# A change to a kernel

A Trainium2 kernel in Tile. Each change is traced through the code before it is run; then its result is given, and at the end why.

## The inputs

From the reference program:

~~~python
D_MODEL = 1024
BATCH = 1
SEQ = 512
DEPTH = 1
CTX_LEN = 256
GRID_W = 64
N_MOD = 6
ADA_SCALE = 0.5
LN_EPS = 1e-5
DN_ALPHA = (2 * DEPTH) ** 0.25
DN_BETA = (8 * DEPTH) ** -0.25
SSD_HEADS = 8
SSD_HEAD_DIM = 64
SSD_INNER = SSD_HEADS * SSD_HEAD_DIM
SSD_GROUPS = 2
SSD_STATE = 128
SSD_CONV = 3
SSD_CHUNK = 128
SSD_XBC = SSD_INNER + 2 * SSD_GROUPS * SSD_STATE
RWKV_HEADS = 4
RWKV_HEAD_DIM = 64
RWKV_WIDTH = RWKV_HEADS * RWKV_HEAD_DIM
RWKV_DECAY_LORA = 64
RWKV_ICLR_LORA = 64
RWKV_GATE_LORA = 128
RWKV_COLS = 3 * RWKV_WIDTH + 2 * RWKV_DECAY_LORA + 2 * RWKV_ICLR_LORA + RWKV_GATE_LORA
RWKV_LNX_EPS = 64e-5
GLA_HEADS = 4
GLA_KEY_DIM = 32
GLA_VAL_DIM = 64
GLA_K_WIDTH = GLA_HEADS * GLA_KEY_DIM
GLA_V_WIDTH = GLA_HEADS * GLA_VAL_DIM
GLA_GATE_LORA = 16
GLA_GATE_NORMALIZER = 16.0
GLA_CHUNK = 16
MIX_WIDTH = SSD_INNER + RWKV_WIDTH + GLA_V_WIDTH
N_EXPERTS = 64
TOP_K = 8
N_GROUPS = 8
TOPK_GROUPS = 4
EXPERT_DIM = 256
SHARED_DIM = 256
ROUTED_SCALE = 2.5
def setup_inputs(seed=0):
    out = dict(first_inputs(seed))
    for name, value in second_inputs(seed + 1).items():
        if name != "x":
            out[name + "_2"] = value
    return out
def setup_inputs(seed=0):
    import zlib
    import numpy as np
    out = dict(_drawn_inputs(seed))
    spreads = {}
    factors = {'ssd_conv_b': 3.512,
     'ssd_d': 3.195,
     'rwkv_w2': 3.695,
     'rwkv_a0': 6.4,
     'rwkv_kk': 2.67,
     'rwkv_lnx_w': 3.084,
     'rwkv_lnx_b': 4.662,
     'gla_norm_w': 2.88,
     'g_subln_2': 3.53,
     'g_ffn_2': 2.874,
     'g_final_2': 2.796}
    for name, (base, spread) in spreads.items():
        noise = np.random.default_rng([zlib.crc32(name.encode()), seed]).standard_normal(out[name].shape)
        drawn = base * np.exp(spread * noise) if base else spread * noise
        out[name] = jnp.asarray(drawn.astype(out[name].dtype))
    for name, factor in factors.items():
        out[name] = (out[name] * factor).astype(out[name].dtype)
    return out
~~~

## The kernel

This version passes the check below. Parts that the changes do not touch are left out, as marked.

~~~python
import math
from collections import deque
from contextlib import ExitStack
import numpy as np
import concourse.bacc as bacc
import concourse.bass as bass
import concourse.tile as tile
from concourse import mybir
from concourse._compat import with_exitstack
from concourse.bass_utils import run_bass_kernel_spmd
F32 = mybir.dt.float32
F32R = mybir.dt.float32r
# ... lines 13 to 16 left out
OP = mybir.AluOpType
AX = mybir.AxisListType
PSUM = bass.MemoryType.PSUM
DRAM = bass.MemoryType.DRAM
P = 128
D = 1024
KT = D // P
T = 512
TC = 256
TA = T + TC
NT = T // P
NTA = TA // P
NCH = TA // 64
LN_EPS = 1e-5
# ... lines 31 to 34 left out
def bc(ap, n):
    return ap.unsqueeze(len(ap.shape)).to_broadcast(list(ap.shape) + [n])
class Kernel:
# ... lines 38 to 44 left out
    def pool(self, name, bufs=1, space=None, ctx=None, side=None):
# ... lines 46 to 69 left out
    def ln_stats(self, pool, x, eps, tag):
        nc = self.nc
        st = pool.tile([P, 2, 6], F32, tag=tag + "st", name=tag + "st")
# ... lines 73 to 76 left out
        rs = pool.tile([P, 1], F32, tag=tag + "rs", name=tag + "rs")
        self.rstd(rs, mv[:, 1:2], 1.0, eps)
        return mv[:, 0:1], rs
    def consts(self):
# ... lines 81 to 88 left out
        self.identb = cp.tile([P, P], BF16, name="identb")
        nc.vector.tensor_copy(self.identb, self.ident)
        self.identr = cp.tile([P, P], F32R, name="identr")
# ... lines 92 to 124 left out
    def ada_chunk(self, n, wt, m, rows):
        nc = self.nc
        pm = (self.sm if rows == 2 else self.acc)(f"adap{n}")
# ... lines 128 to 132 left out
    def ada_first(self, loaded, chunks):
        nc = self.nc
        for n in chunks:
# ... lines 136 to 139 left out
            pv = pc[:, :8].rearrange("p (j r) -> p r j", r=2)
# ... lines 141 to 145 left out
    def ada_rest(self, chunks, w):
        nc = self.nc
        for n in chunks:
            m = self.ada_chunk(n, *self.ada_load(n, w), 1)
            which, half = n // 2, n % 2
# ... lines 151 to 153 left out
    def make_u(self, rest, prep, each):
        nc, I = self.nc, self.I
        V, G = nc.vector, nc.gpsimd
# ... lines 157 to 159 left out
        with ExitStack() as cx:
# ... lines 161 to 164 left out
            with ExitStack() as c2:
                aw = self.pool("adaw", bufs=2, ctx=c2)
                def load(*ts):
                    for t in ts:
                        src = I["ctx"][0, t * P:(t + 1) * P, :] if t < 2 else I["x"][0, (t - 2) * P:(t - 1) * P, :]
# ... lines 170 to 176 left out
                for t in (2, 3, 4, 5, 0, 1):
                    mu, rs = self.ln_stats(lp, lns[t], LN_EPS, "ln")
                    V.tensor_scalar(lns[t], lns[t], mu, rs, OP.subtract, OP.mult)
                def turn(k):
                    for (t0, n, r) in ((2, 4, 0), (0, 2, 1)):
                        pt = self.sm(f"ut{k}_{t0}")
                        for j in range(n):
                            nc.tensor.transpose(pt[:, j * P:(j + 1) * P], lns[t0 + j][:, k * P:(k + 1) * P], self.ident)
                        w = n * P
                        uf = lp.tile([P, 512], F32, tag="uf", name=f"uf{k}_{t0}", bufs=4)[:, :w]
                        sc, sh = self.sc1[:, r, k:k + 1], self.sh1[:, r, k:k + 1]
                        if n == 4:
                            V.tensor_scalar(uf, pt[:, :w], sc, sh, OP.mult, OP.add)
                        else:
                            nc.scalar.activation(uf, pt[:, :w], AF.Identity, bias=sh, scale=sc)
                        h, l = self.uh[:, k, t0 * P:t0 * P + w], self.ul[:, k, t0 * P:t0 * P + w]
                        nc.scalar.copy(h, uf)
                        (G if n == 2 else V).tensor_tensor(l, uf, h.bitcast(F32), OP.subtract)
                    each(k)
# ... lines 196 to 227 left out
    def toks(self, w, j, n, t, name, out=None):
        h, l = w
        pm = self.acc(name)[:, :n] if out is None else out
# ... lines 231 to 234 left out
    def project(self, cx, cs, rest):
# ... lines 236 to 285 left out
        nc.scalar.activation(self.gdr, self.gdr, AF.Tanh, scale=0.5)
# ... lines 287 to 293 left out
        with ExitStack() as cx:
            xp = self.pool("xp", bufs=2, ctx=cx)
            for g in range(4):
                w = self.wgran(5 + g, f"wx{g}")
                xsT = None
                for m in range(2):
                    j = g * 2 + m
                    if g < 2:
                        if m == 0:
                            xsT = xp.tile([P, 2, TA], F32, tag="xsT", name=f"xsT{g}", bufs=1)
                        dst = xsT[:, m]
                    else:
                        dst = self.bmT[:, m] if g == 2 else self.cmT[:, m]
# ... lines 307 to 342 left out
        nc.scalar.activation(dx, x, AF.Copy, scale=self.omx[:, j:j + 1])
# ... lines 344 to 365 left out
    def to_tok(self, dst, feats, n):
        nc = self.nc
        for t in range(0, n, 2):
            pt = self.sm("tt")
# ... lines 370 to 374 left out
    def ssd(self):
        nc = self.nc
        V, G = nc.vector, nc.gpsimd
        FWD, BWD = [0, 1, 2, 3, 4, 5], [1, 0, 5, 4, 3, 2]
        with ExitStack() as cx:
# ... lines 380 to 391 left out
            pv = pa[:, :96].rearrange("p (d t h) -> p d t h", d=2, t=NTA)
# ... lines 393 to 426 left out
            for t in range(2, NTA):
                xt = t - 2
                ts_, xs_ = slice(t * P, (t + 1) * P), slice(xt * P, (xt + 1) * P)
# ... lines 430 to 433 left out
                for d, tri in ((0, self.triu), (1, self.tril)):
# ... lines 435 to 440 left out
                    S = s2.tile([P, 8, P], F32, tag=f"sc{d}", name=f"sc{d}{t}")
                    for g in range(2):
                        pl = self.sm(f"seg{t}{d}{g}").rearrange("p (h l) -> p h l", l=P)
# ... lines 444 to 460 left out
                for d in range(2):
                    po = self.sm(f"yo{t}{d}")
# ... lines 463 to 471 left out
    def rms_groups(self, pool, dst, y, group, w, tag, gate=None):
# ... lines 473 to 478 left out
        ss = pool.tile([P, g], F32, tag=tag + "s", name=tag + "s")
# ... lines 480 to 487 left out
    def cums(self, pool, src, d, tag):
        nc = self.nc
        L = pool.tile([P, TA], F32, tag=tag + "L", name=tag + "L")
        E = pool.tile([P, TA], F32, tag=tag + "E", name=tag + "E")
        tot = pool.tile([P, NCH], F32, tag=tag + "T", name=tag + "T")
# ... lines 493 to 502 left out
    def gla(self):
        nc = self.nc
        V, G = nc.vector, nc.gpsimd
        FWD, BWD = [0, 1, 2, 3, 4, 5], [1, 0, 5, 4, 3, 2]
        with ExitStack() as cx:
# ... lines 508 to 519 left out
            for d, order in ((0, FWD), (1, BWD)):
# ... lines 521 to 531 left out
                L, E, tot = self.cums(gp, g, d, "gc")
# ... lines 533 to 558 left out
                for t in order:
                    pt = self.sm(f"gkt{d}{t}")[:, :P]
# ... lines 561 to 563 left out
                    st = g2.tile([P, 2, 256], F32, tag="gst", name=f"gsts{d}{t}")
                    for c in ((0, 1) if d == 0 else (1, 0)):
# ... lines 566 to 570 left out
                        if prev is None:
                            S = st[:, c]
                        else:
                            S = gp.tile([P, 256], F32, tag=f"gS{d}", name=f"gS{d}{t}{c}", bufs=11)
                            V.scalar_tensor_tensor(S, prev, dc[:, 2 * t + c:2 * t + c + 1], st[:, c], OP.mult, OP.add)
                        prev = S
            for t in range(2, NTA):
                xt = t - 2
                po = self.sm(f"go{t}")[:, :256].rearrange("p (h v) -> p h v", v=64)
                sc = []
                for d in range(2):
                    kc, qx, qq = qs[d]
                    for h in range(4):
                        hs = slice(h * 32, h * 32 + 32)
                        G.tensor_copy(qcs[d][hs, h], qx[hs, xt * P:(xt + 1) * P])
                    pl = self.sm(f"gsc{t}{d}").rearrange("p (h i) -> p h i", i=P)
                    nc.tensor.matmul(pl, kc[:, xt * P:(xt + 1) * P], qcs[d], start=True, stop=True)
                    S = g2.tile([P, 4, P], F32, tag=f"gs{d}", name=f"gss{t}{d}")
# ... lines 589 to 604 left out
    def rwkv(self):
        nc, I = self.nc, self.I
        V, G = nc.vector, nc.gpsimd
        ORDER = ([0, 1, 2, 3, 4, 5], [1, 0, 5, 4, 3, 2])
        pc = self.pcol
        with ExitStack() as cx:
            rp = self.rp = self.pool("rw", ctx=cx)
            w2 = self.w2 = rp.tile([P, 256], F32, name="w2")
# ... lines 613 to 620 left out
            V.tensor_scalar(self.omka, pc[:, PC["ka"]:PC["ka"] + 2], -1.0, 1.0, OP.mult, OP.add)
# ... lines 622 to 648 left out
            S = []
# ... lines 650 to 672 left out
    def rwkv_first(self, d, t, n):
        nc = self.nc
        V, G = nc.vector, nc.gpsimd
# ... lines 676 to 680 left out
        for X, O, sg_ in ((Q, QA, -1.0), (K, KA, 1.0)):
            for h in range(2):
                hs = slice(h * 64, h * 64 + 64)
# ... lines 684 to 702 left out
        V, G = nc.vector, nc.gpsimd
# ... lines 704 to 717 left out
    def rwkv_prep(self, d, t):
        nc = self.nc
        V, G = nc.vector, nc.gpsimd
# ... lines 721 to 723 left out
        ts_ = slice(t * P, (t + 1) * P)
        isx = t >= 2
        sh = [P, 2, P]
        tile_ = lambda tag, bufs=None: r2.tile(sh, F32, tag=f"{tag}{d}", name=f"{tag}{d}{t}", **({"bufs": bufs} if bufs else {}))
# ... lines 728 to 741 left out
        L, E = tile_("L", 1), tile_("E", 1)
# ... lines 743 to 751 left out
        nc.scalar.activation(dC, tot, AF.Exp, scale=-EC)
        ex = tile_("ex", 1)
        nc.scalar.activation(ex, L, AF.Exp, scale=EC)
        kd = tile_("kd", 1)
        for m in range(2):
            V.tensor_scalar(kd[:, m], a[:, m], pc[:, PC["ka"] + m:PC["ka"] + m + 1], self.omka[:, m:m + 1], OP.mult, OP.add)
# ... lines 758 to 771 left out
        nc.scalar.activation(E, E, AF.Exp, scale=-EC)
# ... lines 773 to 779 left out
    def rwkv_step(self, d, t, n, ready, S):
        nc = self.nc
        V, G = nc.vector, nc.gpsimd
# ... lines 783 to 796 left out
        pt = heads(ps("T0"))
# ... lines 798 to 830 left out
        hv = lambda ap: ap.rearrange("p m (h k) -> p (m h) k", h=2)
# ... lines 832 to 845 left out
        for h in range(2):
            hs = slice(h * 64, h * 64 + 64)
            for m in range(2):
                j = 2 * m + h
                for c in range(2):
                    cs = slice(c * 64, c * 64 + 64)
                    pm, pg = pmg[c][hs, 0, m], pmg[c][hs, 1, m]
# ... lines 853 to 859 left out
            py = ps("py")[:, :256].rearrange("p (m i) -> p m i", m=2)
# ... lines 861 to 878 left out
        for c in ((0, 1) if d == 0 else (1, 0)):
# ... lines 880 to 888 left out
            S = Sn
# ... lines 890 to 892 left out
    def rwkv_out(self, xt, y, ks, g2w, r2):
        nc = self.nc
        V, G = nc.vector, nc.gpsimd
# ... lines 896 to 908 left out
        st = r2.tile([P, 4, 6], F32, tag="gst", name=f"rst{xt}")
# ... lines 910 to 914 left out
        rs = r2.tile([P, 4], F32, tag="grs", name=f"rrs{xt}")
# ... lines 916 to 924 left out
    def transpose_split(self, h, l, srcs):
# ... lines 926 to 929 left out
        for k0 in range(0, KT, per):
            pt = self.sm("tsp")
# ... lines 932 to 934 left out
            pv = pt[:, :per * w].rearrange("p (k t) -> p k t", k=per)
            self.split(h[:, k0:k0 + per], l[:, k0:k0 + per], pv)
    def rowvec(self, pool, name, ap):
        t = pool.tile([P, ap.shape[-1]], F32, name=name)
        self.nc.sync.dma_start(t, ap.to_broadcast([P, ap.shape[-1]]))
        return t
    def normalize(self, pool, dst, src, tag):
        V = self.nc.vector
        mu, rs = self.ln_stats(pool, src, LN_EPS, tag)
        nb = pool.tile([P, 1], F32, tag=tag + "nb", name=tag + "nb")
        V.scalar_tensor_tensor(nb, mu, -1.0, rs, OP.mult, OP.mult)
        self.nc.scalar.activation(dst, src, AF.Identity, bias=nb, scale=rs)
# ... lines 947 to 951 left out
    def granule(self, kind, dt, n, name):
        q = self.free[kind]
        q.append(q.popleft())
        pool, tag = q[-1]
        return pool.tile([P, 2048], dt, tag=tag, name=name + kind, bufs=1)[:, :n]
    def load(self, src, name):
        raw = self.granule("r", F32, src.shape[-1], name)
        self.nc.sync.dma_start(raw, src)
# ... lines 960 to 965 left out
    def gran(self, src, name):
        return self.parts(self.load(src, name))
    def mix_out(self, cx, shared, begin):
        nc, I = self.nc, self.I
        V, G = nc.vector, nc.gpsimd
# ... lines 971 to 988 left out
        rw = r2.tile([P, D], F32, tag="hr", name="rw", bufs=1)[:, :512].rearrange("p (k n) -> p k n", k=KT)
# ... lines 990 to 992 left out
        self.hT = [None] * NT
        def out(t, *gs_):
            for g in gs_:
                gs = slice(g * 256, g * 256 + 256)
                pm = self.acc(f"wo{g}{t}")[:, :256]
                for k in range(KT):
                    c = slice(k * 256, k * 256 + 256)
                    self.mm3(pm, yT[t][0][:, k], yT[t][1][:, k], w[g][0][:, c], w[g][1][:, c], k == 0, k == KT - 1)
                tm = r2.tile([P, 256], F32, tag="mt", name=f"mt{g}{t}")
                V.tensor_tensor(tm, pm, g1b[:, gs], OP.mult)
                V.scalar_tensor_tensor(self.x[:, t, gs], self.x[:, t, gs], ALPHA, tm, OP.mult, OP.add)
        hs = [None] * NT
        def norm(t):
# ... lines 1006 to 1009 left out
            h = hs[t] = r2.tile([P, D], F32, tag="hr", name=f"h{t}", bufs=1)
# ... lines 1011 to 1014 left out
        def turn(t):
            self.hT[t] = [hp.tile([P, KT, P], F32R, tag=f"T{i}{t}", name=f"h{i}{t}") for i in range(2)]
            self.transpose_split(self.hT[t][0], self.hT[t][1], [hs[t]])
            self.route(t, r2, rb, rh, rl)
# ... lines 1019 to 1025 left out
        turn(0)
        norm(1)
        out(3, 1, 2, 3)
        turn(1)
        norm(2)
        shared(0)
        turn(2)
        norm(3)
        shared(1)
        turn(3)
# ... lines 1036 to 1038 left out
    def route(self, t, r2, rb, rh, rl):
        V = self.nc.vector
        E = 64
        pm = self.sm(f"rt{t}")[:, :E]
        for k in range(KT):
            self.mm3(pm, self.hT[t][0][:, k], self.hT[t][1][:, k], rh[:, k], rl[:, k], k == 0, k == KT - 1)
        s = r2.tile([P, E], F32, tag="s", name=f"s{t}")
        sel = r2.tile([P, E], F32, tag="sel", name=f"sel{t}")
        self.nc.scalar.activation(s, pm, AF.Sigmoid)
# ... lines 1048 to 1062 left out
        V.tensor_tensor(sel3, sel3, bc(gm[:, 0], 8), OP.mult)
        V.tensor_tensor(sel3, sel3, bc(gm[:, 1], 8), OP.add)
# ... lines 1065 to 1067 left out
        mask = self.mask[:, t]
        V.tensor_scalar(mask, sel, 1e30, None, OP.is_equal)
        pp = self.sm(f"pl{t}")[:, :E]
        for j in range(t):
            self.nc.tensor.matmul(pp, self.ones, self.mask[:, j], start=(j == 0), stop=False)
        self.nc.tensor.matmul(pp, self.triu, mask, start=(t == 0), stop=True)
        V.tensor_tensor(self.place[:, t], pp, mask, OP.mult)
        wts = r2.tile([P, E], F32, tag="wt", name=f"wts{t}")
        sm = r2.tile([P, 1], F32, tag="sm", name=f"sum{t}")
        V.tensor_tensor(wts, s, mask, OP.mult)
        V.tensor_reduce(sm, wts, AX.X, OP.add)
        V.reciprocal(sm, sm)
        V.tensor_scalar(wts, wts, sm, 2.5, OP.mult, OP.mult)
        for i in range(1, 4):
            part = self.tok[:, t, :, i]
            V.tensor_copy(part, wts)
            if i < 3:
                V.tensor_tensor(wts, wts, part, OP.subtract)
    def select(self, pool, dst, wt, places, toks, name):
# ... lines 1087 to 1095 left out
        nc.vector.tensor_copy(dst, ps[:, :1])
        nc.vector.tensor_reduce(wt, ps[:, 1:], AX.X, OP.add)
    def hidden(self, name, gr, ep, xh, xl):
        nc = self.nc
        pg = self.acc(name + "gu")
        for k in range(KT):
            c = slice(k % 4 * 512, k % 4 * 512 + 512)
            self.mm3(pg, xh[:, k], xl[:, k], gr[k // 4][0][:, c], gr[k // 4][1][:, c], k == 0, k == KT - 1)
        hid = ep.tile([P, 256], F32, tag="hid", name=name + "hid")
        nc.scalar.activation(hid, pg[:, :256], AF.Silu)
        nc.vector.tensor_tensor(hid, hid, pg[:, 256:], OP.mult)
        return hid
    def down(self, name, g2, ep, hid, put):
        nc = self.nc
        h2, l2 = [g.rearrange("p (k n) -> p k n", k=2) for g in g2]
        pt = self.sm(name + "ht")[:, :256].rearrange("p (k t) -> p k t", k=2)
        for k in range(2):
            nc.tensor.transpose(pt[:, k], hid[:, k * P:(k + 1) * P], self.ident)
        th = ep.tile([P, 2, P], F32R, tag="th", name=name + "th")
        tl = ep.tile([P, 2, P], F32R, tag="tl", name=name + "tl")
        self.split(th, tl, pt)
        for half in range(2):
            py = self.acc(name + f"y{half}")
            hs = slice(half * 512, half * 512 + 512)
            for k in range(2):
                self.mm3(py, th[:, k], tl[:, k], h2[:, k, hs], l2[:, k, hs], k == 0, k == 1)
            put(half, py)
# ... lines 1123 to 1129 stand in the diff
            sp = self.pool("slots", ctx=cx)
            self.mask, self.place = [sp.tile([P, NT, E], F32, name=n) for n in ("mask", "place")]
            self.tok = sp.tile([P, NT, E, 4], BF16, name="tok")
            self.tokb = sp.tile([P, NT], BF16, name="tokb")
            self.endr = sp.tile([1, P + 4], BF16, name="endr")
            V.tensor_copy(self.tokb, self.tokf)
            V.tensor_copy(self.endr, self.endf[:1])
            V.tensor_copy(self.tok[:, :, :, 0], self.iotap.unsqueeze(1).to_broadcast([P, NT, E]))
            self.ntot = sp.tile([1, 1], I32, name="ntot")
            self.oe, self.ob = [sp.tile([P, 32], F32, name=n) for n in ("oe", "ob")]
            oei = sp.tile([1, 32], I32, name="oei")
            with ExitStack() as c2:
                self.grans(self.pool("ew", ctx=c2), 2, 5)
                es = self.pool("es", bufs=2, ctx=c2)
                xg = [es.tile([P, D], F32, name="xg0", bufs=1)]
                G.memset(xg[0], 0.0)
                late = []
                def job(name, gr, x, put):
                    hid = self.hidden(name, gr, es, *x)
# ... lines 1149 to 1152 left out
                def find(j):
                    if j >= E + NJ:
                        return
                    idx[j] = [es.tile([P, 1], dt, tag=tag, name=f"{tag}{j}", bufs=5) for dt, tag in ((U32, "idx"), (F32, "wt"))]
                    if j < E:
                        self.select(es, *idx[j], lambda t: self.place[:, t, j:j + 1], lambda t: self.tok[:, t, j], f"sel{j}")
                    else:
                        self.select_job(self.ep, *idx[j], self.oe[:, j - E:j - E + 1], self.ob[:, j - E:j - E + 1], f"sel{j}")
# ... lines 1161 to 1164 left out
                def putter(name, end, scale=None):
                    yo = []
                    def put(half, py):
                        if half == 0:
                            yo.append(es.tile([P, D], F32, tag="yo", name="yo" + name))
                        o = yo[0][:, half * 512:half * 512 + 512]
                        if scale is None:
                            nc.scalar.copy(o, py)
                        else:
                            nc.scalar.activation(o, py, AF.Copy, scale=scale)
                        if half == 1:
                            end(yo[0])
                    return put
                src = lambda w: [w[:, i * 2048:(i + 1) * 2048] for i in range(3)]
                with ExitStack() as c3:
                    sh = []
                    def shared(t):
                        if t is None:
                            w = src(I["sh_pack"])
# ... lines 1184 to 1188 left out
                        job(f"sh{t}", sh, self.hT[t],
# ... lines 1190 to 1193 left out
                xg.append(ep.tile([P, D], F32, name="xg1", bufs=1))
                G.memset(xg[1], 0.0)
                for e in range(E + NJ):
                    if e == 8:
                        with ExitStack() as c3:
                            self.overflow_lists(self.pool("ol", ctx=c3), NJ)
# ... lines 1200 to 1203 left out
                    if e < E:
                        w = I["exp_pack"][e]
                    else:
                        er = nc.values_load(oei[:, e - E:e - E + 1], engines=(mybir.EngineType.SP,), min_val=0, max_val=63)
                        w = I["exp_pack"][bass.ds(er, 1)].rearrange("e p n -> p (e n)")
                    w = src(w)
# ... lines 1210 to 1222 left out
            self.overflow(sp, NJ)
    def select_job(self, pool, dst, wt, oe, ob, name):
        V = self.nc.vector
        E = 64
        one = pool.tile([P, E], F32, tag="one", name=name + "one")
        V.tensor_scalar(one, self.iota[:, :E], oe, None, OP.is_equal)
        pr = pool.tile([P, NT, 3, E], F32, tag="opr", name=name + "pr", bufs=1)
        pj = pool.tile([P, NT], F32, tag="opj", name=name + "pj")
        V.tensor_tensor(pr[:, :, 0], self.place, one.unsqueeze(1).to_broadcast([P, NT, E]), OP.mult)
        V.tensor_reduce(pj, pr[:, :, 0], AX.X, OP.add)
        V.scalar_tensor_tensor(pj, ob.to_broadcast([P, NT]), -float(P), pj, OP.mult, OP.add)
        pk = pool.tile([P, NT, 3], F32, tag="opk", name=name + "pk")
        for t in range(NT):
            V.tensor_tensor(pr[:, t], self.tok[:, t, :, 1:].rearrange("p e a -> p a e"), one.unsqueeze(1).to_broadcast([P, 3, E]), OP.mult)
        V.tensor_reduce(pk, pr, AX.X, OP.add)
# ... lines 1238 to 1240 left out
        self.select(pool, dst, wt, lambda t: pj[:, t:t + 1], lambda t: tk[:, t], name)
    def combine(self, done):
        nc, I = self.nc, self.I
        V, G = nc.vector, nc.gpsimd
        with ExitStack() as cx:
# ... lines 1246 to 1248 left out
            a = [m1.tile([P, D], F32, name=f"cy{t}") for t in range(NT)]
# ... lines 1250 to 1260 left out
    def overflow_lists(self, rp, nj):
        nc = self.nc
        V = nc.vector
        NO = 32
        pc = self.sm("cnt")[:, :64]
        for t in range(NT):
            nc.tensor.matmul(pc, self.ones, self.mask[:, t], start=(t == 0), stop=(t == NT - 1))
# ... lines 1268 to 1275 left out
        for i0 in range(0, NO, 8):
            le = rp.tile([P, 8, 64], F32, tag="le", name=f"le{i0}", bufs=1)
            V.tensor_tensor(le, cb.unsqueeze(1).to_broadcast([P, 8, 64]), bc(self.iota[:, i0:i0 + 8], 64), OP.is_le)
            V.tensor_reduce(self.oe[:, i0:i0 + 8], le, AX.X, OP.add)
            V.tensor_tensor(le, le, nb.unsqueeze(1).to_broadcast([P, 8, 64]), OP.mult)
            V.tensor_reduce(self.ob[:, i0:i0 + 8], le, AX.X, OP.add)
        V.tensor_tensor(self.ob, self.iota[:, :NO], self.ob, OP.subtract)
        V.tensor_scalar(self.ob, self.ob, 1.0, None, OP.add)
    def overflow(self, sp, j0):
        nc, I = self.nc, self.I
        V, G = nc.vector, nc.gpsimd
        ic = sp.tile([P, 1], F32, name="ic")
        V.memset(ic, float(j0))
        n = nc.values_load(self.ntot, min_val=0, max_val=31 - j0)
        with self.tc.For_i(0, n):
            with ExitStack() as cx:
# ... lines 1292 to 1294 left out
                V.tensor_scalar(one, self.iota[:, :32].unsqueeze(1).to_broadcast([P, 2, 32]), ic, None, OP.is_equal)
                ej = op.tile([P, 3], F32, name="oej")
                for i, src in enumerate((self.oe, self.ob)):
                    V.tensor_tensor(one[:, i], one[:, i], src, OP.mult)
                V.tensor_reduce(ej[:, :2], one, AX.X, OP.add)
# ... lines 1300 to 1309 left out
                x = op.tile([P, D], F32, name="oxg")
# ... lines 1311 to 1315 left out
                yo = op.tile([P, D], F32, name="oyo")
                def put(half, py):
                    nc.scalar.activation(yo[:, half * 512:half * 512 + 512], py, AF.Copy, scale=wt)
# ... lines 1319 to 1326 left out
    def norm_T(self, pool, gcol, name, jt, pt_):
        nc = self.nc
        V = nc.vector
        h = pool.tile([P, KT, T], F32R, tag="uh", name=name + "h")
        l = pool.tile([P, KT, T], F32R, tag="ul", name=name + "l")
        def tile_(t):
            ts_ = slice(t * P, (t + 1) * P)
            ss = self.n2.tile([P, 2], F32, tag="ss", name=f"{name}s{t}")
            for k in range(2):
                jk = self.pst(*jt, f"{name}j{t}{k}")
                nc.scalar.activation(jk, self.x[:, t, k * 512:(k + 1) * 512], AF.Square, accum_out=ss[:, k:k + 1])
            V.tensor_tensor(ss[:, :1], ss[:, :1], ss[:, 1:], OP.add)
            self.rstd(ss[:, :1], ss[:, :1], 1.0 / D, RMS_EPS)
            dg = self.n2.tile([P, P], F32, tag="dg", name=f"{name}d{t}")
            V.tensor_scalar(dg, self.ident, ss[:, :1], None, OP.mult)
            for k0 in range(0, KT, 4):
                pt = self.pst(*pt_, f"{name}p{t}{k0}").rearrange("p (k t) -> p k t", k=4)
                for k in range(4):
                    nc.tensor.matmul(pt[:, k], self.x[:, t, (k0 + k) * P:(k0 + k + 1) * P], dg, start=True, stop=True)
                for k in range(4):
                    g = gcol[:, k0 + k:k0 + k + 1]
                    hv, lv = h[:, k0 + k, ts_], l[:, k0 + k, ts_]
                    nc.scalar.activation(hv, pt[:, k], AF.Copy, scale=g)
                    V.scalar_tensor_tensor(lv, pt[:, k], g, hv.bitcast(F32), OP.mult, OP.subtract)
        return h, l, tile_
    def rope(self, dst, src, cs, sn, heads, half):
        V = self.nc.vector
        n = heads * 2 * half
        s4 = src.rearrange("p (h a d) -> p h a d", h=heads, a=2)
        d4 = dst.rearrange("p (h a d) -> p h a d", h=heads, a=2)
        t = self.w2.tile([P, 288], F32, tag="rtmp", name="rtmp")[:, :n].rearrange("p (h a d) -> p h a d", h=heads, a=2)
        sh = [P, heads, half]
        for a in range(2):
            V.tensor_tensor(t[:, :, a], s4[:, :, 1 - a], sn[:, a].unsqueeze(1).to_broadcast(sh), OP.mult)
            V.tensor_tensor(d4[:, :, a], s4[:, :, a], cs.unsqueeze(1).to_broadcast(sh), OP.mult)
        self.nc.gpsimd.tensor_tensor(dst, dst, t.rearrange("p h a d -> p (h a d)"), OP.add)
    def idx_weights(self, l):
        return [self.gran(self.I["w_in_pack"][l, :, k * 1184:(k + 1) * 1184], f"wi{l}x{k}") for k in range(2)]
    def block2(self, start):
        nc, I = self.nc, self.I
        with ExitStack() as cx:
# ... lines 1368 to 1373 left out
            norm = lambda l: self.norm_T(self.u, cols[:, l * 16:l * 16 + 8], f"nm{l}", ("po", 1), ("acc", 3))
# ... lines 1375 to 1377 left out
            for l in range(2):
                with ExitStack() as c2:
                    mh, ml = self.mixer2(l, c2, *nm[:2])
                with ExitStack() as c2:
                    up = self.pool(f"uf{l}", ctx=c2)
                    nf = self.norm_T(up, cols[:, l * 16 + 8:l * 16 + 16], f"nf{l}", ("lg", 2), ("pt", 2))
                    self.out2(l, mh, ml, nf[2])
                    self.dump(f"xm{l}", self.x)
                    if l == 0:
                        nm = norm(1)
                        self.ffn(l, c2, *nf[:2], nm[2])
                    else:
                        self.ffn(l, c2, *nf[:2], self.final(c2))
                self.dump(f"xf{l}", self.x)
    def pst(self, tag, bufs, name):
        return self.ps.tile([P, 512], F32, tag=tag, name=name, bufs=bufs)
    def mixer2(self, l, cx, uh, ul):
        nc, I = self.nc, self.I
        V, G = nc.vector, nc.gpsimd
# ... lines 1397 to 1408 stand in the diff
        sn = rp[:, 128:384].rearrange("p (t a d) -> p t a d", t=NT, a=2)
        csi = rp[:, 384:448].rearrange("p (t d) -> p t d", t=NT)
        sni = rp[:, 448:576].rearrange("p (t a d) -> p t a d", t=NT, a=2)
        lam_init = 0.8 - 0.6 * math.exp(-0.3 * l)
        lv = at.tile([P, 4, 64], F32, name="lv")
        for j, nm in enumerate(("lam_q1_2", "lam_k1_2", "lam_q2_2", "lam_k2_2")):
            nc.sync.dma_start(lv[:, j], I[nm][l:l + 1].to_broadcast([P, 64]))
        lm = at.tile([P, 2], F32, name="lm")
        V.tensor_tensor(lv[:, 0::2], lv[:, 0::2], lv[:, 1::2], OP.mult)
        V.tensor_reduce(lm, lv[:, 0::2], AX.X, OP.add)
        nc.scalar.activation(lm, lm, AF.Exp)
        nlam = at.tile([P, 1], F32, name="nlam")
        V.tensor_tensor(nlam, lm[:, 1:2], lm[:, 0:1], OP.subtract)
        V.tensor_scalar(nlam, nlam, lam_init, None, OP.subtract)
# ... lines 1423 to 1429 stand in the diff
                late.pop(0)()
        def indexer():
            w = self.wx if l == 0 else self.idx_weights(l)
            for t in range(NT):
                ts_ = slice(t * P, (t + 1) * P)
                pm = self.acc(f"pi{t}")[:, :296]
                for k in range(KT):
                    c = slice(k % 4 * 296, k % 4 * 296 + 296)
                    self.mm3(pm, uh[:, k, ts_], ul[:, k, ts_], w[k // 4][0][:, c], w[k // 4][1][:, c], k == 0, k == KT - 1)
# ... lines 1439 to 1445 stand in the diff
                G.tensor_copy(st[:, :8, 2], st[:, :8, 0])
                G.tensor_copy(st[:, 8, 1], st[:, 8, 0])
                V.tensor_tensor(st[:, 8, 2], r3[:, 8], st[:, 8, 0].bitcast(F32), OP.subtract)
                def turn(t=t, st=st, ts_=ts_):
                    for j0, n in ((0, 4), (4, 4), (8, 1)):
                        pt = self.pst("pt", 2, "iT").bitcast(F32R)[:96, :n * P].rearrange("p (m q) -> p m q", m=n)
                        for m in range(n):
                            nc.tensor.transpose(pt[:, m], st[:, j0 + m].rearrange("p a d -> p (a d)"), self.identr)
                        if n == 4:
                            nc.scalar.copy(iqT[:, j0:j0 + 4, ts_], pt)
                        else:
# ... lines 1457 to 1466 stand in the diff
                for k in range(KT):
# ... lines 1468 to 1483 stand in the diff
        sc = [None] * NT
        def score(b):
            n = (b + 1) * P
            bs = slice(b * P, (b + 1) * P)
            sc[b] = s = at.tile([P, T], F32, tag="sc", bufs=3, name=f"sc{b}")[:, :n]
            for j in range(8):
                pd = self.pst("lg", 2, f"ix{b}{j}")[:, :n]
                nc.tensor.matmul(pd, iqT[:, j, bs], ikT[:, :n], start=True, stop=True)
                if j == 0:
                    V.tensor_scalar(s, pd, 0.0, iw[:, b, j:j + 1], OP.max, OP.mult)
                else:
                    r = w2.tile([P, T], F32, tag="lg", name=f"rl{b}{j}", bufs=4)[:, :n]
                    nc.scalar.activation(r, pd, AF.Relu)
                    V.scalar_tensor_tensor(s, r, iw[:, b, j:j + 1], s, OP.mult, OP.add)
            V.memset(s[:64, n - 64:], NEG)
            self.dump(f"isc{l}{b}", s)
        def rounds(b, r0, r1):
            s = sc[b]
            for r_ in range(r0, r1):
                m8 = w2.tile([P, 8], F32, tag="m8", name=f"m8{b}{r_}")
                V.max(m8, s)
                V.match_replace(s, m8, s, PICKED)
# ... lines 1506 to 1520 stand in the diff
            V.tensor_scalar(mxv, mxv, -0.125, None, OP.mult)
            return pl, lg, mxv
        def pv(out, p, v, c0, w, b):
            n = b + 1
            pt = self.pst("pt", 2, "pT")[:, :n * P].rearrange("p (s q) -> p s q", s=n)
            for s in range(n):
                nc.tensor.transpose(pt[:, s], p[:, s * P:(s + 1) * P], self.ident)
            st = w2.tile([P, NT, P], F32, tag="pTs", name="pTs")[:, :n]
# ... lines 1529 to 1607 stand in the diff
        for g, t in [(g, t) for g in (0, 1) for t in range(NT)] + [(g, t) for t in range(NT) for g in (2, 3)]:
            gs_ = slice(g * 256, g * 256 + 256)
            ts_ = slice(t * P, (t + 1) * P)
            if t == 0:
                w[g] = self.gran(self.I["w_out_pack"][l, :, g * 2048:(g + 1) * 2048], f"wo{l}{g}")
            pm = self.acc(f"wo{t}")[:, :256]
            for k in range(KT):
                c = slice(k * 256, k * 256 + 256)
                self.mm3(pm, mh[:, k, ts_], ml[:, k, ts_], w[g][0][:, c], w[g][1][:, c], k == 0, k == KT - 1)
            self.nc.vector.tensor_tensor(self.x[:, t, gs_], self.x[:, t, gs_], pm, OP.add)
            if g == 3:
                done(t)
    def ffn(self, l, cx, uh, ul, done):
        nc, I = self.nc, self.I
        V = nc.vector
        hp = self.pool(f"hid{l}", ctx=cx)
        h2 = self.pool(f"hid2{l}", bufs=2, ctx=cx)
        NF = 11
        for grp in range(2):
            f0 = grp * NF
            hh = hp.tile([P, NF, T], F32R, tag="hh", name=f"hh{grp}")
            hl = hp.tile([P, NF, T], F32R, tag="hl", name=f"hl{grp}")
            for f in range(0, NF, 2):
                nf = min(2, NF - f)
                sl = slice((f0 + f) * 1024, (f0 + f + nf) * 1024)
                wg = self.gran(I["w_gate_pack"][l, :, sl], f"wg{l}{grp}{f}")
                wu = self.gran(I["w_up_pack"][l, :, sl], f"wu{l}{grp}{f}")
                for j in range(nf):
                    ps = []
                    for nm, (wh, wl) in (("g", wg), ("u", wu)):
                        pm = self.acc(f"ff{nm}")
                        for hs in (slice(0, 256), slice(256, 512)) if grp + f == 0 else (slice(0, T),):
                            for k in range(KT):
                                c = slice((j * 8 + k) * P, (j * 8 + k + 1) * P)
                                self.mm3(pm[:, hs], wh[:, c], wl[:, c], uh[:, k, hs], ul[:, k, hs], k == 0, k == KT - 1)
                        ps.append(pm)
# ... lines 1644 to 1647 left out
            for half in range(2):
                hs_ = slice(half * 512, half * 512 + 512)
                pd = [self.pst(tag, bufs, f"dn{t}") for t, (tag, bufs) in enumerate((("lg", 2), ("lg", 2), ("pt", 2), ("pt", 2)))]
                def down(t, f, n, w):
                    ts_ = slice(t * P, (t + 1) * P)
                    for j in range(n):
                        c = slice(j * 512, j * 512 + 512)
                        self.mm3(pd[t], hh[:, f + j, ts_], hl[:, f + j, ts_], w[0][:, c], w[1][:, c], f + j == 0, f + j == NF - 1)
                o = (half * 22 + f0) * 512
                w = [(f, n, self.gran(I["w_down_pack"][l, :, o + f * 512:o + (f + n) * 512], f"wd{l}{grp}{half}{f}"))
# ... lines 1658 to 1660 left out
                for t in range(NT):
# ... lines 1662 to 1664 left out
                    if grp + half == 2:
                        done(t)
    def rms_rows(self, pool, dst, src, g, tag):
        nc = self.nc
        ss = pool.tile([P, 1], F32, tag=tag + "ss", name=tag + "ss")
        nc.scalar.activation(dst, src, AF.Square, accum_out=ss)
        self.rstd(ss, ss, 1.0 / D, RMS_EPS)
        nc.vector.scalar_tensor_tensor(dst, src, ss, g, OP.mult, OP.mult)
    def final(self, cx):
# ... lines 1674 to 1677 left out
        def tile_(t):
            y = p2.tile([P, D], F32, tag="y", name=f"fy{t}")
# ... lines 1680 to 1682 left out
    def mixer(self, c1):
        rest = self.mixer_consts(c1)
        self.mx = self.pool("mx", ctx=c1)
        with ExitStack() as cs:
            with ExitStack() as cx:
                self.up = self.pool("u", ctx=cx)
                self.project(cx, cs, rest)
            with ExitStack() as cx:
                aw = self.pool("adaw2", ctx=cx)
                self.mods = self.dram.tile([4, D], F32, name="mods")
# ... lines 1693 to 1713 left out
PCOLS = [("c", 8), ("c_ctx", 8), ("conv_w", 24), ("conv_b", 8), ("mu", 36), ("w0", 4), ("a0", 4), ("kk", 2),
         ("ka", 2), ("rk", 2), ("gb", 2)]
# ... lines 1716 to 1725 left out
CONSTS = [("ident", P), ("ones", P), ("mhalf", 32), ("lowrow", P), ("negrow", 64), ("triu", P), ("iota", P), ("iota1", P), ("iotap", 1),
# ... lines 1727 to 1730 left out
def const_arrays():
# ... lines 1732 to 1735 left out
    v = {"ident": r == q, "ones": full(1.0, P), "mhalf": full(-0.5, 32), "lowrow": full(q < 64, P), "negrow": full(NEG, 64),
# ... lines 1737 to 1753 left out
def pack(inputs):
    g = {k: np.asarray(inputs[k]) for k in inputs}
    cols = {"c": col(g["c"]), "c_ctx": col(g["c_ctx"]), "conv_w": col(g["ssd_conv_w"][0]), "conv_b": col(g["ssd_conv_b"][0]),
            "mu": col(g["rwkv_mu"][0]), "w0": col(g["rwkv_w0"][0]), "a0": col(g["rwkv_a0"][0]), "kk": col(g["rwkv_kk"][0]),
            "ka": col(g["rwkv_ka"][0]), "rk": col(g["rwkv_rk"][0]), "gb": col(g["gla_gb"][0])}
# ... lines 1759 to 1763 left out
def pack_experts(w1, w3, w2):
# ... lines 1765 to 1767 left out
    b = w2.reshape(e, 2, P, D).transpose(0, 2, 1, 3).reshape(e, P, 2048)
# ... lines 1769 to 1805 left out
    a.update(levels=level_array(), rope=rope_array())
    return a
def kernel(**inputs):
# ... lines 1809 to 1811 left out
    for name, a in layout(d).items():
        arrays[f"in_{name}_dram"] = a
        I[name] = nc.dram_tensor(f"in_{name}_dram", a.shape, mybir.dt.from_np(a.dtype), kind="ExternalInput").ap()
# ... lines 1815 to 1819 left out
~~~

## The check

Each version is built for the chip and then run in the instruction-level simulator with its race detector on. The run must end, and the outputs must be finite and agree with the reference within bounds. A version can fail by a data race, a semaphore race, a deadlock, NaN or inf, wrong values, a read of memory that it has not written, or a refusal by the build. The simulator fills memory that was never written with NaN and refuses most reads of bytes that still belong to an earlier tile. Tile gives a tile its slot at its first write; tiles of one tag take their slots in the order in which the code first writes them, while other ready work may be reordered; a deadlock over slots is found when the kernel is built. The race detector takes semaphore waits and drains, with what follows from them, as order. Queue order serves between TensorE's matmuls and transposes, except in the row-tile case below; on another engine it does not order a compute instruction's write after an earlier compute instruction's read, whatever the distance. It also counts as data races, when nothing orders them, two engines on one PSUM bank and 32-partition quadrant, reads included; two matmuls from different row tiles of one tiling mode into one bank and quadrant; and two Pool instructions in which different Q7 cores both read or both write the same 16 partitions, the cores being counted from each operand's start partition. A wait on an engine's compute instruction covers its earlier compute instructions. Most reads of SBUF or PSUM bytes last written under another tensor's name are refused, padding included.

## Change 1, to the kernel above

~~~diff
--- before.py
+++ after.py
@@ -1123,7 +1123,7 @@
     def moe(self):
         nc, I = self.nc, self.I
         V, G = nc.vector, nc.gpsimd
-        E, NJ = 64, 3
+        E, NJ = 64, 1
         self.hrows = self.dram.tile([T, D], F32, name="hrows")
         self.yrows = self.dram.tile([T, D], F32, name="yrows")
         with ExitStack() as cx:
@@ -1397,12 +1397,11 @@
         at = self.pool(f"at{l}", ctx=cx)
         self.w2 = self.pool(f"w2{l}", bufs=2, ctx=cx)
         w2 = self.w2
-        qA, kA = [at.tile([P, 4, T], F32, name=n) for n in ("qA", "kA")]
-        vA, vB = [at.tile([P, NT, 512], F32, name=n) for n in ("vA", "vB")]
-        iqT = at.tile([96, 8, T], F32R, tag="iq", name="iqT")
+        new_set = lambda name: at.tile([P, 10, T], F32R, tag="set", bufs=2, name=name)
+        iqT = new_set("iqT")[:96, :8]
         ikT = at.tile([96, T], F32R, name="ikT")
         iw = at.tile([P, NT, 8], F32, name="iw")
-        mixA = at.tile([P, NT, 512], F32, name="mixA")
+        mix = at.tile([P, NT, D], F32, name="mix")
         rp = at.tile([P, 576], F32, name="rope")
         nc.sync.dma_start(rp, I["rope"])
         cs = rp[:, 0:128].rearrange("p (t d) -> p t d", t=NT)
@@ -1423,7 +1422,6 @@
         gs = at.tile([P, P], F32, name="gs")
         nc.sync.dma_start(gs, I["g_subln_2"][l:l + 1].to_broadcast([P, P]))
         V.tensor_scalar(gs, gs, 1.0 - lam_init, None, OP.mult)
-        SEG = {"qa": qA, "ka": kA, "va": vA, "vb": vB}
         late = []
         def catch_up():
             while late:
@@ -1439,7 +1437,7 @@
                 r = w2.tile([P, 288], F32, tag="ri", name=f"ri{t}")
                 self.rope(r, pm[:, :288], csi[:, t], sni[:, t], 9, 16)
                 nc.scalar.activation(iw[:, t], pm[:, 288:296], AF.Copy, scale=1 / 16.0)
-                st = w2.tile([P, 9, 3, 32], F32R, tag="rs", name=f"rs{t}", bufs=1)
+                st = w2.tile([P, 864], F32R, tag="st", name=f"rs{t}").rearrange("p (h a d) -> p h a d", h=9, a=3)
                 r3 = r.rearrange("p (h d) -> p h d", h=9)
                 nc.scalar.copy(st[:, :, 0], r3)
                 V.tensor_tensor(st[:, :8, 1], r3[:, :8], st[:, :8, 0].bitcast(F32), OP.subtract)
@@ -1457,10 +1455,15 @@
                             nc.scalar.copy(ikT[:, ts_], pt[:, 0])
                 catch_up()
                 late.append(turn)
+        sets, vals = {}, {}
         def project(what, half):
             o = 2368 + ("qa", "ka", "va", "qb", "kb", "vb").index(what) * 4096 + half * 2048
             wh, wl = self.gran(I["w_in_pack"][l, :, o:o + 2048], f"wi{l}{what}{half}")
-            dst = SEG[what]
+            key = what[1] + str(half)
+            if what[0] == "q":
+                sets[key] = new_set("set" + key)
+            elif what[0] == "v":
+                vals[key] = at.tile([P, NT, 256], F32, tag="v", bufs=2, name="v" + key)
             for t in range(NT):
                 ts_ = slice(t * P, (t + 1) * P)
                 pm = self.acc(f"pj{what}{t}")[:, :256]
@@ -1468,16 +1471,29 @@
                     c = slice(k * 256, k * 256 + 256)
                     self.mm3(pm, uh[:, k, ts_], ul[:, k, ts_], wh[:, c], wl[:, c], k == 0, k == KT - 1)
                 if what[0] == "v":
-                    nc.scalar.copy(dst[:, t, half * 256:half * 256 + 256], pm)
+                    nc.scalar.copy(vals[key][:, t], pm)
                     catch_up()
                     continue
                 r = w2.tile([P, 256], F32, tag="rq", name=f"rq{what}{t}")
                 self.rope(r, pm, cs[:, t], sn[:, t], 4, 32)
-                def turn(r=r, ts_=ts_):
-                    pt = self.pst("pt", 2, "hT")[:, :256].rearrange("p (m q) -> p m q", m=2)
-                    for m in range(2):
-                        nc.tensor.transpose(pt[:, m], r[:, m * P:(m + 1) * P], self.ident)
-                    nc.scalar.copy(dst[:, half * 2:half * 2 + 2, ts_], pt)
+                st = w2.tile([P, 864], F32R, tag="st", name=f"st{what}{t}")[:, :768].rearrange("p (j d) -> p j d", j=6)
+                if what[0] == "q":
+                    r3 = r.rearrange("p (j d) -> p j d", j=4)
+                    nc.scalar.copy(st[:, :4, :64], r3)
+                    G.tensor_copy(st[:, :4, 64:], st[:, :4, :64])
+                    V.tensor_tensor(st[:, 4:].rearrange("p a (e d) -> p (a e) d", e=2), r3, st[:, :4, :64].bitcast(F32), OP.subtract)
+                else:
+                    r4 = r.rearrange("p (a e d) -> p a e d", a=2, e=2)
+                    s4 = st[:, :4].rearrange("p (a e) (u d) -> p a (e u) d", a=2, u=2)
+                    hv = s4[:, :, 0::3]
+                    nc.scalar.copy(hv, r4)
+                    V.tensor_tensor(s4[:, :, 1:3], r4, hv.bitcast(F32), OP.subtract)
+                def turn(st=st, ts_=ts_):
+                    for j0, n, o in ((0, 4, 0), (4, 2, 8)) if what[0] == "q" else ((0, 4, 4),):
+                        pt = self.pst("pt", 2, "hT").bitcast(F32R)[:, :n * P].rearrange("p (m q) -> p m q", m=n)
+                        for m in range(n):
+                            nc.tensor.transpose(pt[:, m], st[:, j0 + m], self.identr)
+                        nc.scalar.copy(sets[key][:, o:o + n, ts_], pt)
                 catch_up()
                 late.append(turn)
         Mb = [None] * NT
@@ -1506,15 +1522,20 @@
             if r1 == 16:
                 Mb[b] = at.tile([P, T], BF16, tag="Mb", bufs=3, name=f"Mb{b}")[:, :s.shape[-1]]
                 V.tensor_scalar(Mb[b], s, PICKED, NEG, OP.not_equal, OP.mult)
-        def logits(q, k, b, j, name, mask=None):
+        def logits(kind, i, b, j, mask=None):
+            name = f"l{kind}{b}{i}{j}"
             n = (b + 1) * P
-            hs = slice(j % 2 * 64, j % 2 * 64 + 64)
-            pl = self.pst("lg", 2, name)[:, :n]
-            nc.tensor.matmul(pl, q[hs, j // 2, b * P:n], k[hs, j // 2, :n], start=True, stop=False)
+            nn = max(n, 256)
+            S = sets[f"{kind}{i}"]
+            bs, hs = slice(b * P, n), slice(j % 2 * 64, j % 2 * 64 + 64)
+            pl = self.pst("lg", 2, name)
+            nc.tensor.matmul(pl[:, :nn], S[:, j, bs], S[:, 4 + j, :nn], start=True, stop=False)
+            nc.tensor.matmul(pl[:, :nn], S[hs, 8 + j // 2, bs], S[hs, 4 + j, :nn], start=False, stop=False)
             if mask is None:
-                nc.tensor.matmul(pl[:, n - 64:], self.lowrow[:1], self.negrow[:1], start=False, stop=True)
+                nc.tensor.matmul(pl[:, n - 64:n], self.lowrow[:1], self.negrow[:1], start=False, stop=True)
             else:
-                nc.tensor.matmul(pl, self.identb, mask, start=False, stop=True)
+                nc.tensor.matmul(pl[:, :n], self.identb, mask, start=False, stop=True)
+            pl = pl[:, :n]
             lg = w2.tile([P, T], F32, tag="lg", name=name + "e", bufs=4)[:, :n]
             mxv = w2.tile([P, 1], F32, tag="mxv", name=name + "m", bufs=4)
             V.tensor_reduce(mxv, pl, AX.X, OP.max)
@@ -1529,79 +1550,72 @@
             nc.scalar.copy(st, pt)
             for s in range(n):
                 nc.tensor.matmul(out, st[:, s], v[:, s, c0:c0 + w], start=(s == 0), stop=(s == n - 1))
-        def attend(b):
-            po = self.pst("po", 1, f"oA{b}").rearrange("p (h d) -> p h d", h=8)
-            rA = w2.tile([P, 8], F32, tag="rA", name=f"rA{b}")
-            for h in range(8):
-                pl, lg, mxv = logits(qA, kA, b, h, f"lA{b}{h}", Mb[b])
-                nc.scalar.activation(lg, pl, AF.Exp, bias=mxv, scale=0.125, accum_out=rA[:, h:h + 1])
-                pv(po[:, h], lg, vA, h * 64, 64, b)
+        po = self.pst("po", 1, f"po{l}").rearrange("p (a n) -> p a n", a=2)
+        unit = [0]
+        def out():
+            unit[0] += 1
+            return po[:, unit[0] % 2]
+        def attend(b, i):
+            o = out().rearrange("p (h d) -> p h d", h=4)
+            rA = w2.tile([P, 4], F32, tag="rA", name=f"rA{b}{i}")
+            for j in range(4):
+                pl, lg, mxv = logits("a", i, b, j, Mb[b])
+                nc.scalar.activation(lg, pl, AF.Exp, bias=mxv, scale=0.125, accum_out=rA[:, j:j + 1])
+                pv(o[:, j], lg, vals[f"a{i}"], j * 64, 64, b)
             V.reciprocal(rA, rA)
-            V.tensor_tensor(mixA[:, b].rearrange("p (h d) -> p h d", h=8), po, bc(rA, 64), OP.mult)
-        def differ(b, mh, ml):
-            bs = slice(b * P, (b + 1) * P)
-            po = self.pst("po", 1, f"oB{b}").rearrange("p (h d) -> p h d", h=4)
-            for h in range(4):
+            V.tensor_tensor(mix[:, b, i * 256:i * 256 + 256].rearrange("p (h d) -> p h d", h=4), o, bc(rA, 64), OP.mult)
+        def differ(b, i):
+            o = out().rearrange("p (h d) -> p h d", h=2)
+            for h in range(2):
                 ps_ = []
-                rB = w2.tile([P, 2], F32, tag="rB", name=f"rB{b}{h}")
+                rB = w2.tile([P, 2], F32, tag="rB", name=f"rB{b}{i}{h}")
                 for c in range(2):
-                    pl, lg, mxv = logits(qB, kB, b, 2 * h + c, f"lB{b}{h}{c}")
+                    pl, lg, mxv = logits("b", i, b, 2 * h + c)
                     nc.scalar.activation(lg, pl, AF.Exp, bias=mxv, scale=0.125, accum_out=rB[:, c:c + 1])
                     ps_.append(lg)
                 V.reciprocal(rB, rB)
                 V.tensor_tensor(rB[:, 1:2], rB[:, 1:2], nlam, OP.mult)
                 V.tensor_scalar(ps_[1], ps_[1], rB[:, 1:2], None, OP.mult)
                 V.scalar_tensor_tensor(ps_[0], ps_[0], rB[:, 0:1], ps_[1], OP.mult, OP.add)
-                pv(po[:, h], ps_[0], vB, h * P, P, b)
-            ob = w2.tile([P, 512], F32, tag="ob", name=f"ob{b}", bufs=1)
-            ss = w2.tile([P, 4], F32, tag="obs", name=f"obs{b}")
-            nc.scalar.activation(ob, po.rearrange("p h d -> p (h d)"), AF.Square)
-            ob3 = ob.rearrange("p (h d) -> p h d", h=4)
-            V.tensor_reduce(ss, ob3, AX.X, OP.add)
+                pv(o[:, h], ps_[0], vals[f"b{i}"], h * P, P, b)
+            ss = w2.tile([P, 2], F32, tag="obs", name=f"obs{b}{i}")
+            m = mix[:, b, 512 + i * 256:512 + i * 256 + 256].rearrange("p (h d) -> p h d", h=2)
+            nc.scalar.activation(m, o, AF.Square)
+            V.tensor_reduce(ss, m, AX.X, OP.add)
             self.rstd(ss, ss, 1.0 / P, RMS_EPS)
-            V.tensor_tensor(ob3, po, bc(ss, P), OP.mult)
-            G.tensor_tensor(ob3, ob3, gs.unsqueeze(1).to_broadcast([P, 4, P]), OP.mult)
-            for k0, src in ((0, mixA[:, b]), (4, ob)):
+            V.tensor_tensor(m, o, bc(ss, P), OP.mult)
+            G.tensor_tensor(m, m, gs.unsqueeze(1).to_broadcast([P, 2, P]), OP.mult)
+        def finish(b, mh, ml):
+            bs = slice(b * P, (b + 1) * P)
+            for k0 in (4, 0):
                 pt = self.pst("pt", 2, "mT").rearrange("p (k t) -> p k t", k=4)
                 for k in range(4):
-                    nc.tensor.transpose(pt[:, k], src[:, k * P:(k + 1) * P], self.ident)
+                    nc.tensor.transpose(pt[:, k], mix[:, b, (k0 + k) * P:(k0 + k + 1) * P], self.ident)
                 self.split(mh[:, k0:k0 + 4, bs], ml[:, k0:k0 + 4, bs], pt)
         indexer()
-        project("qa", 0)
         for b in range(1, NT):
             score(b)
-        project("qa", 1)
+        project("qb", 0)
         rounds(1, 0, 8)
-        project("ka", 0)
+        project("kb", 0)
         rounds(1, 8, 16)
-        project("ka", 1)
-        rounds(2, 0, 6)
-        project("va", 0)
-        rounds(2, 6, 12)
-        project("va", 1)
-        rounds(2, 12, 16)
-        qkB = at.tile([P, 2, 4, T], F32, tag="iq", name="qkB")
-        qB, kB = qkB[:, 0], qkB[:, 1]
-        SEG.update(qb=qB, kb=kB)
-        attend(0)
-        project("qb", 0)
-        attend(1)
-        project("qb", 1)
-        rounds(3, 0, 4)
-        project("kb", 0)
-        rounds(3, 4, 8)
-        attend(2)
-        project("kb", 1)
-        rounds(3, 8, 12)
         project("vb", 0)
-        rounds(3, 12, 16)
-        project("vb", 1)
+        for steps in (
+                (("qb", 1), (differ, 0, 0), (differ, 1, 0), (2, 0, 6), ("kb", 1), (differ, 2, 0), (differ, 3, 0), (2, 6, 12), ("vb", 1)),
+                (("qa", 0), (differ, 0, 1), (differ, 1, 1), (2, 12, 16), ("ka", 0), (differ, 2, 1), (differ, 3, 1), (3, 0, 6), ("va", 0)),
+                (("qa", 1), (attend, 0, 0), (attend, 1, 0), (3, 6, 12), ("ka", 1), (attend, 2, 0), (3, 12, 16), (attend, 3, 0), ("va", 1))):
+            for f, *a in steps:
+                if isinstance(f, str):
+                    project(f, *a)
+                elif isinstance(f, int):
+                    rounds(f, *a)
+                else:
+                    f(*a)
         mh = self.u.tile([P, KT, T], F32R, tag="uh", name=f"mh{l}")
         ml = self.u.tile([P, KT, T], F32R, tag="ul", name=f"ml{l}")
         for b in range(NT):
-            differ(b, mh, ml)
-            if b == 0:
-                attend(3)
+            attend(b, 1)
+            finish(b, mh, ml)
         return mh, ml
     def out2(self, l, mh, ml, done):
         w = [None] * 4
~~~

### Trace

1. The hunks, in order.
   - `moe`: `E, NJ = 64, 3` becomes `64, 1`. This shortens the static loop and moves more jobs into `overflow`.
   - `mixer2` allocation: `qA`, `kA`, `vA`, `vB` and the `iq` tag go. `set` ([P,10,T], 2 bufs) and `mix` ([P,4,1024]) come in, and `iqT` becomes `new_set("iqT")[:96, :8]`.
   - `SEG` is removed.
   - Indexer staging: tag `rs` (1 buf) becomes tag `st` (864 wide, 2 bufs).
   - `project`: writes `sets[key]` or `vals[key]` (tag `v`, 2 bufs). It stages high/low F32R parts in `st` and transposes through PSUM tag `pt`.
   - `logits`: one F32 matmul becomes two F32R matmuls plus the mask matmul, on PSUM tag `lg`.
   - `attend`, `differ`: one `po` bank is used in two halves.
   - The call order at the end is rewritten, including what follows `indexer()`.

2. `NJ = 1`. `for e in range(E + NJ)` runs 65 trips, and `find` stops at `j >= E + NJ`. `overflow_lists(..., NJ)` and `overflow(sp, NJ)` take the same value, and `ic` starts at `float(j0)` = 1. The dynamic bound becomes `max_val=31 - j0` = 30, and `oe`/`ob` hold 32 columns. The job after the last static one is therefore index 1, and the numbering is consistent. Lines 1268 to 1275, which form `ntot`, are left out. Nothing printed breaks.

3. Space.
   - Removed per partition: `qA`, `kA`, `vA`, `vB`, `mixA` at 8192 bytes each, `iq` at 16384, `rs` at 3456 and `ob` at 2048, in all 62848.
   - Added: `set` 2 x 20480, `v` 2 x 4096, `mix` 16384 and `st` 2 x 3456, in all 72448.
   - Growth is about 9.4 KiB. The totals of the granule pool and `self.u` are left out, so the sum cannot be formed. This stays a residual risk.

4. Set slots. The order of first writes is iqT, b0, b1, a0, a1 over two slots. b1 takes iqT's slot, and the last readers of iqT, `score(1..3)`, are traced before `project("qb", 1)`. a0 follows `differ(3, 0)`, and a1 follows `differ(3, 1)`. `vals` has the same pattern: va0 comes after `differ(3, 0)` and va1 after `differ(3, 1)`. No slot waits on a later reader, so no cycle arises.

5. Deferred turns in `project`. Each turn is queued by `late.append(turn)` and run by the next `catch_up()`. `key` belongs to the particular call, so a late turn still writes the right set. Is b0 complete before `differ(0, 0)`? The last "kb" turn is run by `project("vb", 0)`, whose v branch calls `catch_up()` and appends nothing. The same holds for vb1, va0 and va1 before their readers. This closes for the q/k/v sets.

6. Staging and the split product. For q, `st[:, :4, :64]` holds the high part, `[64:]` its copy, and `st[:, 4:]` the residuals, two heads per 128 columns. For k, `s4` merges (e u): indices 0 and 3 are high, 1 and 2 are residual. An even head is thus [hi, lo] and an odd head [lo, hi]. The first matmul contracts 128 rows: qhi times (khi + klo). The second takes `S[hs, 8 + j // 2]` against `S[hs, 4 + j]`. Its rows `hs` are 0..63 for even j and 64..127 for odd j, which are exactly the khi rows. The three-term product is correct.

7. `logits` at b = 0: `nn` = 256, so keys 0..255 are read; all four blocks are written by then. Only `pl[:, :n]` is used afterwards. `start=True` on the first matmul clears the bank's bits, as the Trainium skill's PSUM page describes, and the following two accumulate. `Mb[0]` stays None, so `lowrow` and `negrow` serve.

8. `po` halves. `pv` uses `start=True` on its first matmul and finishes its group before the next opens, so clearing bits in the shared bank does not disturb finished data. Both halves are one tile, so accesses by different engines are tracked together.

9. Rounds. Block 1 takes 0-8 and 8-16; block 2 takes 0-6, 6-12, 12-16; block 3 takes 0-6, 6-12, 12-16. `Mb[2]` exists before `attend(2, 0)`, and `Mb[3]` before `attend(3, 0)`. This closes.

10. The call order after `indexer()`. The old order was `indexer()`, `project("qa", 0)`, then the scores. The new one is `indexer()` followed at once by `for b in range(1, NT): score(b)`. Who runs the indexer's last turn? Its loop ends each trip with `catch_up()` then `late.append(turn)`.
    - t = 0: the list is empty; turn0 is queued.
    - t = 1: turn0 runs; turn1 is queued.
    - t = 2: turn1 runs; turn2 is queued.
    - t = 3: turn2 runs; turn3 is queued.

    The function ends there, as `sets, vals = {}, {}` and `def project` follow directly. turn3 remains in `late`.

11. What turn3 writes: `nc.scalar.copy(iqT[:, j0:j0 + 4, ts_], pt)` and `nc.scalar.copy(ikT[:, ts_], pt[:, 0])` with `ts_` = 384..511. Does `score` flush it? Its printed body has no `catch_up()`.
    - `score(1)` reads iqT 128..255 and ikT 0..255, written by turn0 and turn1.
    - `score(2)` reads iqT 256..383 and ikT 0..383, written through turn2.
    - `score(3)` has n = 512. `nc.tensor.matmul(pd, iqT[:, j, bs], ikT[:, :n], ...)` reads iqT 384..511 and ikT 384..511.

    Neither range has been written. turn3 runs only in `project("qb", 0)` at its first `catch_up()`, after all scores.

12. Can Tile repair it? Dependencies follow traced accesses. A read traced before the write makes the later write wait for the read, never the reverse. The slots exist because turns 0 to 2 wrote other columns, so the build sees no cycle. The matmul of `score(3)` takes bytes never written in these tiles, or last written under an earlier tensor's name by the mixer or moe pools. In the old order `project("qa", 0)` ran turn3 at its first `catch_up()`, and that is what the removal lost.

13. Weighing. The unwritten read in `score(3)` of layer 0 is certain on every schedule and comes before any output is formed. NaN in the scores would be only its consequence, should the read be let through. Space growth of 9.4 KiB is the one rival that would come earlier, and it cannot be settled from the printed lines. The forecast is that the simulator stops at the first `score(3)` matmul on unwritten columns 384..511 of `iqT` and `ikT`.

Verdict before the run: it reads memory that it has not written, or goes out of bounds (chance of passing: 3 in 100).

### Result

The version read memory that it had not written, or went out of bounds.

~~~text
RuntimeError: Attempt to read data for sbuf tensor iqT_14912 (id: 2145) accessed memory that's potentially conflicting with
  - e64g0l_14339 (line 956, id: 2058)
~~~

## Trying a fix

Steps 10 and 11 found this fault. The message's reader, `iqT_14912`, is the tile they name; the bytes still belong to `e64g0l_14339`, an expert granule made at line 956. A repair must run the indexer's last turn before `score(3)`, so the flush goes directly after `indexer()`.

~~~diff
--- before.py
+++ after.py
@@ -1594,4 +1594,5 @@
                 self.split(mh[:, k0:k0 + 4, bs], ml[:, k0:k0 + 4, bs], pt)
         indexer()
+        catch_up()
         for b in range(1, NT):
             score(b)
~~~

With `catch_up()` the last turn writes columns 384..511 of `iqT` and `ikT` before any score reads them, and the list is empty when `project("qb", 0)` starts. No tile or slot is added. Every other set and value tile is flushed by a "v" projection before its first reader. The build had already passed, so space holds. What remains is a hidden second fault in the untested second block, or in values after `NJ = 1`. Chance of passing: 85 in 100.

The patched version passed the check.

The pass confirms that the indexer's last turn was missing before the scores; the patched version was not run on a chip. The patch cures the fault. It gives up tracing that turn among the matmuls of `project("qb", 0)`, and places it ahead of `score(1)` and `score(2)`, which do not read its columns. The printed lines show no other reader that comes before the flush of its turn. `NJ = 1` and the reworked `logits` passed only together.

## Why change 1 failed

The deciding rule is the check's: most reads of SBUF or PSUM bytes last written under another tensor's name are refused, and the read of `iqT` by the matmul of `score(3)` is one of them. Before the change, the first `catch_up()` in `project("qa", 0)` came ahead of the scores and supplied the write. By the code, a chip would also be harmed: block 3 would be scored from leftover bytes, those of the expert granule among them (not run).

The trace in hindsight. Steps 10 and 11 decided it, and they hold: the trips counted by hand leave one turn queued whose columns a later call reads. Step 12 also named, as one of two cases, bytes last written under an earlier tensor's name, which is the case reported.

Step 3 left the total open because of left-out lines. The result settles that the version builds, so space is no fault. Step 2 also met left-out lines. The pass of the patched version, which differs by one line, shows no fault in the slots, split product, `po` halves and rounds in the simulator. Step 13 expected `ikT` to be unwritten as well; the message names only `iqT`, and the run stopped there.

To carry over. When a change reorders calls around work deferred in a list, count what is still queued after the last loop trip and find the flush that comes before each reader of its output.
